# A change to a kernel

A Trainium2 kernel in Tile for eight cores. Each change is traced through the code before it is run; then its result is given, and at the end why.

## The inputs

From the reference program:

~~~python
D_MODEL = 2048
BATCH = 1
SEQ = 256
DEPTH = 1
GRID_W = 64
CTX_LEN = 256
DA_HEADS = 8
DA_HEAD_DIM = 64
DA_V = 2 * DA_HEAD_DIM
MLA_HEADS = 8
MLA_Q_RANK = 512
MLA_KV_RANK = 256
MLA_NOPE = 128
MLA_ROPE = 64
MLA_V = 128
MLA_SCALE = (MLA_NOPE + MLA_ROPE) ** -0.5
ROPE_DIM = 64
ROPE_THETA = 10000.0
FFN_HIDDEN = -(-8 * D_MODEL // (3 * 256)) * 256
Q_BLOCK = 128
EPS = 1e-6
DA_Q_W = DA_HEADS * 2 * DA_HEAD_DIM
DA_K_W = DA_HEADS * 2 * DA_HEAD_DIM
DA_V_W = DA_HEADS * DA_V
_IN_SIZES = (DA_Q_W, DA_K_W, DA_V_W, MLA_Q_RANK, MLA_KV_RANK, MLA_ROPE, D_MODEL, D_MODEL)
_IN_SPLITS = tuple(sum(_IN_SIZES[:i + 1]) for i in range(len(_IN_SIZES) - 1))
IN_W = sum(_IN_SIZES)
kernel_name = "hybrid_diffattn_mla_gated_dit_block"
_drawn_inputs = setup_float32
def setup_float32(seed: int = 0) -> dict:
    key = jax.random.key(0)
    ks = jax.random.split(key, 22)
    f32 = jnp.float32
    def w(k, shape, fan_in):
        return jax.random.normal(k, shape, f32) * fan_in ** -0.5
    def gain(k, shape):
        return 1.0 + 0.02 * jax.random.normal(k, shape, f32)
    return {
        "x": jax.random.normal(ks[0], (BATCH, SEQ, D_MODEL), f32),
        "c": jax.random.normal(ks[1], (BATCH, D_MODEL), f32),
        "ctx": jax.random.normal(ks[2], (BATCH, CTX_LEN, D_MODEL), f32),
        "c_ctx": jax.random.normal(ks[3], (D_MODEL,), f32),
        "w_ada": w(ks[4], (DEPTH, D_MODEL, 6 * D_MODEL), D_MODEL),
        "b_ada": 0.01 * jax.random.normal(ks[5], (DEPTH, 6 * D_MODEL), f32),
        "norm1_g": gain(ks[6], (DEPTH, D_MODEL)),
        "norm2_g": gain(ks[7], (DEPTH, D_MODEL)),
        "w_in": w(ks[8], (DEPTH, D_MODEL, IN_W), D_MODEL),
        "da_lambda": 0.1 * jax.random.normal(ks[9], (DEPTH, 4, DA_HEAD_DIM), f32),
        "da_subln_g": gain(ks[10], (DEPTH, DA_V)),
        "mla_q_norm_g": gain(ks[11], (DEPTH, MLA_Q_RANK)),
        "mla_kv_norm_g": gain(ks[12], (DEPTH, MLA_KV_RANK)),
        "w_uq": w(ks[13], (DEPTH, MLA_Q_RANK, MLA_HEADS * (MLA_NOPE + MLA_ROPE)), MLA_Q_RANK),
        "w_ukv": w(ks[14], (DEPTH, MLA_KV_RANK, MLA_HEADS * (MLA_NOPE + MLA_V)), MLA_KV_RANK),
        "w_o_da": w(ks[15], (DEPTH, DA_HEADS * DA_V, D_MODEL), DA_HEADS * DA_V),
        "w_o_mla": w(ks[16], (DEPTH, MLA_HEADS * MLA_V, D_MODEL), MLA_HEADS * MLA_V),
        "w_out": w(ks[17], (DEPTH, D_MODEL, D_MODEL), D_MODEL),
        "w_ffn_gate": w(ks[18], (DEPTH, D_MODEL, FFN_HIDDEN), D_MODEL),
        "w_ffn_up": w(ks[19], (DEPTH, D_MODEL, FFN_HIDDEN), D_MODEL),
        "w_ffn_down": w(ks[20], (DEPTH, FFN_HIDDEN, D_MODEL), FFN_HIDDEN),
        "final_norm_g": gain(ks[21], (D_MODEL,)),
    }
def setup_float32(seed=0):
    import zlib
    import numpy as np
    out = dict(_drawn_inputs(seed))
    spreads = {}
    factors = {'b_ada': 3.789,
     'norm1_g': 8.0,
     'norm2_g': 3.873,
     'da_lambda': 8.0,
     'da_subln_g': 24.118,
     'mla_q_norm_g': 8.0,
     'mla_kv_norm_g': 8.0,
     'final_norm_g': 7.496}
    for name, (base, spread) in spreads.items():
        noise = np.random.default_rng([zlib.crc32(name.encode()), seed]).standard_normal(out[name].shape)
        drawn = base * np.exp(spread * noise) if base else spread * noise
        out[name] = __import__('jax').numpy.asarray(drawn.astype(out[name].dtype))
    for name, factor in factors.items():
        out[name] = (out[name] * factor).astype(out[name].dtype)
    return out
def setup_inputs():
    return {k: jnp.asarray(v).astype(jnp.bfloat16) for k, v in setup_float32(0).items()}
~~~

## The kernel

This version passes the check below.

~~~python
import contextlib
import numpy as np
import concourse.bass as bass
from concourse import mybir
BF = mybir.dt.bfloat16
F16 = mybir.dt.float16
F32 = mybir.dt.float32
AF = mybir.ActivationFunctionType
ALU = mybir.AluOpType
AX = mybir.AxisListType
EPS = 1e-6
MLA_SCALE = (128 + 64) ** -0.5
DA_SCALE = 64 ** -0.5
CORES = ("core_a", "core_b", "hbm")
GROUPS = [list(range(8))]
def input_shard_spec():
    return {
        "x": (None, None, CORES),
        "ctx": (None, None, CORES),
        "w_uq": (None, None, CORES),
        "w_ukv": (None, None, CORES),
        "w_o_da": (None, None, CORES),
        "w_o_mla": (None, None, CORES),
        "w_out": (None, None, CORES),
        "w_ffn_gate": (None, None, CORES),
        "w_ffn_up": (None, None, CORES),
        "w_ffn_down": (None, CORES, None),
        "norm1_g": (None, CORES),
        "norm2_g": (None, CORES),
        "final_norm_g": (CORES,),
    }
def _tables():
    t = np.arange(256)
    inv = 10000.0 ** (-np.arange(16, dtype=np.float32) / 16)
    row = (t // 64).astype(np.float32)
    col = (t % 64).astype(np.float32)
    cos = np.zeros((128, 256), np.float32)
    sin = np.zeros((128, 256), np.float32)
    rot = np.zeros((128, 128), np.float32)
    for i in range(128):
        d = i % 64
        pos = row if d < 32 else col
        f = d % 16
        cos[i] = np.cos(pos * inv[f])
        sin[i] = np.sin(pos * inv[f])
        if d % 32 < 16:
            rot[i + 16, i] = -1.0
        else:
            rot[i - 16, i] = 1.0
    return cos, sin, rot
def kernel(tc, ins, outs):
    nc = tc.nc
    out = outs[0]
    V, S, G, T = nc.vector, nc.scalar, nc.gpsimd, nc.tensor
    SP = nc.sync
    cos_np, sin_np, rot_np = _tables()
    cst = np.concatenate([np.eye(128, dtype=np.float32), cos_np, sin_np, rot_np], axis=1)
    cst = np.ascontiguousarray(cst).astype(np.float16)
    d_id = nc.inline_tensor(np.ascontiguousarray(cst[:, 0:128]), name="c_id")
    d_cst = nc.inline_tensor(np.ascontiguousarray(cst[:, 128:]), name="c_cst")
    SYNC = mybir.DependencyInfo(mybir.DependencyClass.Sync, mybir.DependencyReason.DATA)
    chain = []
    def gated(inst, gate):
        if gate is not None:
            tc.add_manual_dep(inst.ins, gate.ins.name, SYNC, reason="an exchange goes first")
        return inst
    def bulk(inst, gate=None):
        gated(inst, gate)
        if len(chain) >= 3:
            tc.add_manual_dep(inst.ins, chain[-3].ins.name, SYNC, reason="keep the DMA queues short for the exchanges")
        chain.append(inst)
        return inst
    with contextlib.ExitStack() as es:
        P = es.enter_context(tc.sbuf_pool(name="P", bufs=1))
        W2 = es.enter_context(tc.sbuf_pool(name="W2", bufs=2))
        PS = es.enter_context(tc.psum_pool(name="PS", bufs=8))
        Ep = es.enter_context(tc.sbuf_pool(name="E", bufs=1))
        ET = mybir.EngineType
        es.enter_context(tc.manual_schedule(engines={ET.SP, ET.PE, ET.Activation, ET.DVE, ET.Pool}))
        def ps(shape, dt=F32):
            return PS.tile(shape, dt, tag="ps", name="ps")
        class Exchange:
            def __init__(self, dsts):
                self.dsts, self.i, self.incs = dsts, 0, []
                self.cc = es.enter_context(contextlib.ExitStack())
                self.h = self.cc.enter_context(tc.collective(replica_groups=GROUPS, shared_outs=dsts, sems=len(dsts)))
            def send(self, src, **pat):
                n_ = len(self.incs)
                pat = pat or dict(repeat="R p f -> S p R f")
                self.incs.append(self.h.remote_dma_broadcast_einops(self.dsts[n_], src, remote_sem=self.h.sems[n_], **pat))
            def wait(self, n=None):
                end = len(self.incs) if n is None else self.i + n
                while self.i < end:
                    self.h.wait_inc(self.h.sems[self.i], self.incs[self.i], acquire=[self.dsts[self.i]])
                    self.i += 1
            def close(self):
                self.wait()
                self.cc.close()
        pid_sp = SP.partition_id()
        xo = P.tile([128, 4, 256], BF, name="xo")
        for i, n_ in ((2, "x"), (0, "ctx")):
            S.dma_start(out=xo[:, i:i + 2, :], in_=ins[n_][0].rearrange("(t p) c -> p t c", p=128))
        id16 = P.tile([128, 128], F16, name="id16")
        S.dma_start(out=id16[:], in_=d_id[:, :])
        stgc = P.tile([32, 128], BF, name="stgc")
        G.dma_start(out=stgc[0:16, :], in_=ins["c"][0, :].rearrange("(k p) -> k p", p=128))
        G.dma_start(out=stgc[16:32, :], in_=ins["c_ctx"][:].rearrange("(k p) -> k p", p=128))
        stgb = P.tile([14, 128], BF, name="stgb")
        S.dma_start(out=stgb[12:14, :], in_=ins["norm1_g"][0, :].rearrange("(b p) -> b p", p=128))
        ssa = P.tile([128, 8, 4], F32, name="ssa")
        hT = Ep.tile([128, 2, 2, 8, 256], F16, name="hT", offset=86528)
        lata = Ep.tile([128, 2, 8, 256], F16, name="lata", offset=102912)
        omla = P.tile([128, 8, 256], BF, name="omla")
        odaa = P.tile([128, 8, 256], BF, name="odaa")
        ma = Ep.tile([128, 2, 8, 256], BF, name="ma", offset=57344)
        ua = P.tile([128, 2, 8, 257], BF, name="ua")
        sta2 = P.tile([128, 8, 2], F32, name="sta2")
        xa = Exchange([ssa[:]] + [hT[:, i // 2, i % 2] for i in range(4)] + [lata[:, 1], lata[:, 0], omla[:], odaa[:], ma[:, 0], ma[:, 1], ua[:, 0], ua[:, 1], sta2[:]])
        stg = P.tile([9, 128], BF, name="stg")
        mhalf = P.tile([128, 4], F32, name="mhalf")
        V.memset(mhalf[:], -0.5)
        onesb = P.tile([128, 1], BF, name="onesb")
        V.memset(onesb[:], 1.0)
        ones32 = P.tile([128, 128], F32, name="ones32")
        V.memset(ones32[:], 1.0)
        wd5 = Ep.tile([128, 2048], BF, name="wd5", offset=65536)
        V.memset(wd5[64:128, :], 0.0)
        hh = P.tile([128, 6, 256], BF, name="hh")
        V.memset(hh[64:128, 5, :], 0.0)
        for dst, src in (
            (stg[0:2, :], ins["norm2_g"][0, :].rearrange("(b p) -> b p", p=128)),
            (stg[2:3, :], ins["da_subln_g"][0:1, :]),
            (stg[3:7, :], ins["mla_q_norm_g"][0, :].rearrange("(s p) -> s p", p=128)),
            (stg[7:9, :], ins["mla_kv_norm_g"][0, :].rearrange("(s p) -> s p", p=128)),
        ):
            G.dma_start(out=dst, in_=src)
        w_ada, w_in = ins["w_ada"], ins["w_in"]
        def ada_load(j, off, gate=None, at=0):
            t = Ep.tile([128, 16, 256], BF, name=f"ada{j}", offset=off)
            for h in range(2):
                bulk(SP.dma_start(
                    out=t[:, 8 * h:8 * h + 8, :],
                    in_=w_ada[0, 1024 * h:1024 * h + 1024, bass.ds(pid_sp * 256 + j * 2048, 256)].rearrange("(k p) c -> p k c", p=128),
                ), gate if h == at else None)
            return t
        def win_load(name, c0, stride, n, off, gate=None, halves=None):
            t = Ep.tile([128, 16, n], BF, name=name, offset=off)
            halves = halves or (2 if n > 128 else 1)
            for h in range(halves):
                r = 2048 // halves
                bulk(SP.dma_start(
                    out=t[:, 16 // halves * h:16 // halves * (h + 1), :],
                    in_=w_in[0, r * h:r * (h + 1), bass.ds(pid_sp * stride + c0, n)].rearrange("(k p) c -> p k c", p=128),
                ), gate if h == 0 else None)
            return t
        ada = {}
        ada[1] = ada_load(1, 0)
        SP.dma_start(
            out=stgb[0:12, :],
            in_=ins["b_ada"][0, :].rearrange("(j c) -> j c", j=6)[:, bass.ds(pid_sp * 256, 256)].rearrange("j (b p) -> j b p", p=128),
        )
        def to_columns(rows, n, name):
            pv = ps([128, n], BF)
            T.transpose(pv[:], rows[:], ident[0:n, 0:n])
            v = P.tile([128, n], F32, name=name)
            V.tensor_copy(v[:], pv[:])
            return v
        ident = P.tile([128, 128], BF, name="ident")
        V.tensor_copy(ident[:], id16[:])
        ssx = P.tile([128, 4], F32, name="ssx")
        def own_stats(i):
            junk = W2.tile([128, 256], BF, name="junk")
            return V.scalar_tensor_tensor(junk[:], xo[:, i, :], 1.0, xo[:, i, :], op0=ALU.mult, op1=ALU.mult, accum_out=ssx[:, i:i + 1])
        def warm(n):
            p = ps([128, 256])
            for _ in range(n):
                T.matmul(p[:], ident[:], xo[:, 0, :], start=True, stop=True)
        for i in (2, 3, 0, 1):
            stats_done = own_stats(i)
        vecc = to_columns(stgc, 32, "vecc")
        cth = P.tile([128, 32], F32, name="cth")
        S.activation(cth[:], vecc[:], AF.Tanh, scale=0.5)
        xa.send(ssx[:])
        xa.wait()
        ada[0] = ada_load(0, 8192, stats_done)
        wlat = win_load("wlat", 3072, 128, 128, 40960)
        csil = P.tile([128, 16, 2], F16, name="csil")
        cs2 = P.tile([128, 32], F32, name="cs2")
        V.scalar_tensor_tensor(cs2[:], cth[:], 1.0, vecc[:], op0=ALU.add, op1=ALU.mult)
        V.tensor_scalar(csil[:].rearrange("p k s -> p s k"), cs2[:].rearrange("p (s k) -> p s k", s=2), 0.5, None, op0=ALU.mult)
        def ada_mv(j, n):
            pp = [ps([128, 2]) for _ in range(2)]
            for k in range(16):
                for b in range(2):
                    T.matmul(pp[b][:, 0:n], ada[j][:, k, b * 128:(b + 1) * 128], csil[:, k, 0:n], start=(k == 0), stop=(k == 15))
            return pp
        msx = P.tile([128, 4], F32, name="msx")
        V.tensor_reduce(msx[:], ssa[:].rearrange("p r t -> p t r"), axis=AX.X, op=ALU.add)
        V.tensor_scalar(msx[:], msx[:], 1.0 / 2048, EPS, op0=ALU.mult, op1=ALU.add)
        rsx = P.tile([128, 4], F32, name="rsx")
        G.tensor_tensor(rsx[:], msx[:], mhalf[:], op=ALU.pow)
        vecb = to_columns(stgb, 14, "vecb")
        bada, g1n = vecb[:, 0:12].rearrange("p (j b) -> p j b", j=6), vecb[:, 12:14]
        modm = P.tile([128, 2, 2, 2], F32, name="modm")
        bt = P.tile([128, 2], F32, name="bt")
        V.tensor_scalar(bt[:], bada[:, 1, :], 1.0, None, op0=ALU.add)
        pp = ada_mv(1, 2)
        dgx = P.tile([128, 4, 128], F16, name="dgx")
        for i in (2, 3, 0, 1):
            V.tensor_scalar(dgx[:, i, :], id16[:], rsx[:, i:i + 1], None, op0=ALU.mult)
        for b in range(2):
            V.tensor_scalar(modm[:, :, 0, b], pp[b][:, 0:2], bt[:, b:b + 1], g1n[:, b:b + 1], op0=ALU.add, op1=ALU.mult)
        pt = [ps([128, 512]) for _ in range(2)]
        for i in (2, 3, 0, 1):
            for b in range(2):
                T.matmul(pt[b][:, i * 128:(i + 1) * 128], xo[:, i, b * 128:(b + 1) * 128], dgx[:, i, :], start=True, stop=True)
        pp = ada_mv(0, 2)
        for b in range(2):
            V.tensor_scalar(modm[:, :, 1, b], pp[b][:, 0:2], bada[:, 0, b:b + 1], None, op0=ALU.add)
        hb = Ep.tile([128, 2, 2, 256], F16, name="hb", offset=113664)
        for st in range(2):
            src = [pt[b][:, (1 - st) * 256:(1 - st) * 256 + 256] for b in range(2)]
            V.tensor_scalar(hb[:, st, 0, :], src[0], modm[:, st, 0, 0:1], modm[:, st, 1, 0:1], op0=ALU.mult, op1=ALU.add)
            hb_done = S.activation(hb[:, st, 1, :], src[1], AF.Identity, bias=modm[:, st, 1, 1:2], scale=modm[:, st, 0, 1:2])
        for i in range(4):
            xa.send(hb[:, i // 2, i % 2, :])
        xa.wait()
        wk = win_load("wk", 1024, 128, 128, 45056, hb_done, 2)
        wuqr = Ep.tile([128, 4, 192], BF, name="wuqr", offset=125440)
        bulk(SP.dma_start(out=wuqr[:], in_=ins["w_uq"][0].rearrange("(s p) c -> p s c", p=128)))
        wukvr = Ep.tile([128, 2, 256], BF, name="wukvr", offset=127488)
        SP.dma_start(out=wukvr[:], in_=ins["w_ukv"][0].rearrange("(s p) c -> p s c", p=128))
        warm(18)
        vecg = to_columns(stg, 9, "vecg")
        g2n, gda, gql, gkl = vecg[:, 0:2], vecg[:, 2:3], vecg[:, 3:7], vecg[:, 7:9]
        gda8 = P.tile([128, 1], F32, name="gda8")
        V.tensor_scalar(gda8[:], gda, 0.8, None, op0=ALU.mult)
        def proj(w, c0, m, st):
            p = ps([128, 256])
            for b in range(2):
                for R in range(8):
                    T.matmul(p[0:m, :], w[:, 2 * R + b, c0:c0 + m], hT[:, st, b, R, :], start=(b == 0 and R == 0), stop=(b == 1 and R == 7))
            return p
        lat = Ep.tile([128, 2, 256], F16, name="lat", offset=117760)
        kT = Ep.tile([128, 512], F16, name="kT", offset=118784)
        qT = Ep.tile([128, 256], F16, name="qT", offset=122880)
        vda = Ep.tile([128, 4, 128], BF, name="vda", offset=119808)
        p = proj(wlat, 0, 128, 0)
        S.copy(lat[:, 1, :], p[:])
        p = proj(wlat, 0, 128, 1)
        lat_done = V.tensor_copy(lat[:, 0, :], p[:])
        xa.send(lat[:, 1, :])
        xa.send(lat[:, 0, :])
        xa.wait()
        cstt = P.tile([128, 640], F16, name="cstt")
        bulk(SP.dma_start(out=cstt[:], in_=d_cst[:, :]), lat_done)
        cosT, sinT, rot = cstt[:, 0:256], cstt[:, 256:512], cstt[:, 512:640]
        wuq = P.tile([128, 4, 192], F16, name="wuq")
        wukv = P.tile([128, 2, 256], F16, name="wukv")
        wv = win_load("wv", 2048, 128, 128, 49152)
        wga = win_load("wga", 3904, 256, 256, 69632)
        wq = win_load("wq", 0, 128, 128, 53248)
        lamr = P.tile([128, 4, 64], BF, name="lamr")
        SP.dma_start(out=lamr[:], in_=ins["da_lambda"][0:1, :, :].broadcast_to([128, 4, 64]))
        gfr = P.tile([128, 256], BF, name="gfr")
        SP.dma_start(out=gfr[:], in_=ins["final_norm_g"][:].rearrange("(o c) -> o c", o=1).broadcast_to([128, 256]))
        wgb = win_load("wgb", 3904 + 2048, 256, 256, 77824)
        womla = P.tile([128, 8, 256], BF, name="womla")
        bulk(SP.dma_start(out=womla[:], in_=ins["w_o_mla"][0, :, :].rearrange("(k p) c -> p k c", p=128)))
        woda = P.tile([128, 8, 256], BF, name="woda")
        bulk(SP.dma_start(out=woda[:], in_=ins["w_o_da"][0, :, :].rearrange("(k p) c -> p k c", p=128)))
        wout = P.tile([128, 16, 256], BF, name="wout")
        for h in range(2):
            bulk(SP.dma_start(out=wout[:, 8 * h:8 * h + 8, :], in_=ins["w_out"][0, 1024 * h:1024 * h + 1024, :].rearrange("(k p) c -> p k c", p=128)))
        ada[2] = ada_load(2, 0)
        ada[4] = ada_load(4, 8192)
        def rope_raw(psrc, m):
            raw = W2.tile([128, 256], F16, name="rraw", bufs=3)
            S.copy(raw[0:m, :], psrc)
            return raw
        def rope_rot(raw, m):
            pr = ps([128, 256])
            T.matmul(pr[0:m, :], rot[0:m, 0:m], raw[0:m, :], start=True, stop=True)
            return pr[0:m, :]
        def rope_mix(dst, pa, pr, m):
            t1 = W2.tile([128, 256], F32, name="rt1")
            t2 = W2.tile([128, 256], F32, name="rt2")
            V.tensor_tensor(t1[0:m, :], pa, cosT[0:m, :], op=ALU.mult)
            V.tensor_tensor(t2[0:m, :], pr, sinT[0:m, :], op=ALU.mult)
            V.tensor_tensor(dst, t1[0:m, :], t2[0:m, :], op=ALU.add)
        latx = lata[:, 1]
        for i in range(4):
            V.tensor_scalar(wuq[:, i, :], wuqr[:, i, :], gql[:, i:i + 1], None, op0=ALU.mult)
        pkx, pkc = ps([128, 256]), ps([128, 256])
        for h in range(2):
            for st, p in ((0, pkx), (1, pkc)):
                for k in range(8 * h, 8 * h + 8):
                    T.matmul(p[:], wk[:, k, :], hT[:, st, k % 2, k // 2, :], start=(k == 0), stop=(k == 15))
        rawk = rope_raw(pkx[:], 128)
        S.copy(kT[:, 0:256], pkc[:])
        for i in range(2):
            S.activation(wukv[:, i, :], wukvr[:, i, :], AF.Copy, scale=gkl[:, i:i + 1])
        skv = Ep.tile([128, 2, 2, 256], BF, name="sqkv", offset=113664)
        V.tensor_tensor(skv[:], lata[:, :, 4:6, :], lata[:, :, 4:6, :], op=ALU.mult)
        pqr = ps([64, 256])
        for i in range(4):
            T.matmul(pqr[:], wuq[:, i, 128:192], latx[:, i, :], start=(i == 0), stop=(i == 3))
        rawq = rope_raw(pqr[:], 64)
        pqn = ps([128, 256])
        for i in range(4):
            T.matmul(pqn[:], wuq[:, i, 0:128], latx[:, i, :], start=(i == 0), stop=(i == 3))
        qn = Ep.tile([128, 256], F16, name="qn", offset=123392)
        S.copy(qn[:], pqn[:])
        pst = ps([128, 4])
        for t in range(4):
            for i in range(2):
                T.matmul(pst[:, t:t + 1], skv[:, t // 2, i, (t % 2) * 128:(t % 2) * 128 + 128], onesb[:], start=(i == 0), stop=(i == 1))
        msl = P.tile([128, 6], F32, name="msl")
        rl = P.tile([128, 6], F32, name="rl")
        V.tensor_scalar(msl[:, 2:6], pst[:], 1.0 / 256, EPS, op0=ALU.mult, op1=ALU.add)
        G.tensor_tensor(rl[:, 2:6], msl[:, 2:6], mhalf[:, 0:4], op=ALU.pow)
        kr = Ep.tile([64, 512], F16, name="kr", offset=124416)
        V.tensor_copy(kr[:, 0:256], lata[0:64, 0, 6, :])
        prkr = rope_rot(latx[:, 6, :], 64)
        rope_mix(kr[:, 256:512], latx[0:64, 6, :], prkr, 64)
        vml = Ep.tile([128, 4, 128], BF, name="vml", offset=120832)
        kn = Ep.tile([128, 512], F16, name="kn", offset=121856)
        ktks = []
        for t in range(4):
            pkv = ps([128, 256])
            for i in range(2):
                T.matmul(pkv[:], lata[:, t // 2, 4 + i, (t % 2) * 128:(t % 2) * 128 + 128], wukv[:, i, :], start=(i == 0), stop=(i == 1))
            ktk = W2.tile([128, 128], F16, name="ktk", bufs=4)
            V.tensor_scalar(ktk[:], pkv[:, 0:128], rl[:, 2 + t:3 + t], None, op0=ALU.mult)
            S.activation(vml[:, t, :], pkv[:, 128:256], AF.Copy, scale=rl[:, 2 + t:3 + t])
            ktks.append(ktk)
        pr = rope_rot(rawq, 64)
        qr = Ep.tile([64, 256], F16, name="qr", offset=123904)
        rope_mix(qr[:], rawq[0:64, :], pr, 64)
        prk = rope_rot(rawk, 128)
        sq = Ep.tile([128, 4, 256], BF, name="sqq", offset=111104)
        S.activation(sq[:], latx[:, 0:4, :], AF.Square)
        def smax_exp(psc, scale):
            mx = W2.tile([128, 1], F32, name="mx", bufs=6)
            V.tensor_reduce(mx[:], psc[:], axis=AX.X, op=ALU.max)
            nb = W2.tile([128, 1], F32, name="nb", bufs=6)
            V.tensor_scalar(nb[:], mx[:], scale, -1.0, op0=ALU.mult, op1=ALU.mult)
            pe = W2.tile([128, 512], BF, name="pe", bufs=6)
            sm = W2.tile([128, 1], F32, name="sm", bufs=6)
            S.activation(pe[:], psc[:], AF.Exp, bias=nb[:], scale=scale, accum_out=sm[:])
            return pe, sm
        def smax_diag(sm, extra):
            r = W2.tile([128, 1], F32, name="rr", bufs=6)
            V.reciprocal(r[:], sm[:])
            dg = W2.tile([128, 128], BF, name="dg", bufs=6)
            if extra is None:
                V.tensor_scalar(dg[:], ident[:], r[:], None, op0=ALU.mult)
            else:
                V.tensor_scalar(dg[:], ident[:], r[:], extra[:], op0=ALU.mult, op1=ALU.mult)
            return dg
        def transpose_probs(parts, name, off):
            aT = Ep.tile([128, 4, 256], BF, name=name, offset=off)
            for h in range(2):
                pa = ps([128, 2, 256])
                for kk in range(2):
                    kt = 2 * h + kk
                    for t in range(2):
                        for i, (pe, dg) in enumerate(parts[t]):
                            T.matmul(pa[:, kk, t * 128:(t + 1) * 128], pe[:, kt * 128:(kt + 1) * 128], dg[:],
                                     start=(i == 0), stop=(i == len(parts[t]) - 1))
                if h == 0:
                    V.tensor_copy(aT[:, 0:2, :], pa[:])
                else:
                    S.copy(aT[:, 2:4, :], pa[:])
            return aT
        def vproj(i):
            p = ps([128, 128])
            st, t = (1, i) if i < 2 else (0, i - 2)
            for b in range(2):
                for R in range(8):
                    T.matmul(p[:], hT[:, st, b, R, t * 128:(t + 1) * 128], wv[:, 2 * R + b, :], start=(b == 0 and R == 0), stop=(b == 1 and R == 7))
            return p
        tg = P.tile([128, 4, 256], BF, name="tg")
        def gate(i, w, b):
            p = proj(w, b * 128, 128, 0)
            S.activation(tg[:, i, :], p[:], AF.Tanh, scale=0.5)
        def put_vda(i, p):
            S.copy(vda[:, i, :], p[:])
        put_vda(0, vproj(0))
        ptk = ps([128, 512], F16)
        for t in range(4):
            T.transpose(ptk[:, t * 128:(t + 1) * 128], ktks[t][:], id16[:])
        V.tensor_copy(kn[:], ptk[:])
        put_vda(1, vproj(1))
        pst = ps([128, 2])
        for t in range(2):
            for i in range(4):
                T.matmul(pst[:, t:t + 1], sq[:, i, t * 128:(t + 1) * 128], onesb[:], start=(i == 0), stop=(i == 3))
        V.tensor_scalar(msl[:, 0:2], pst[:], 1.0 / 512, EPS, op0=ALU.mult, op1=ALU.add)
        G.tensor_tensor(rl[:, 0:2], msl[:, 0:2], mhalf[:, 0:2], op=ALU.pow)
        rq = P.tile([128, 2], F32, name="rq")
        V.tensor_scalar(rq[:], rl[:, 0:2], MLA_SCALE, None, op0=ALU.mult)
        psm = []
        for t in range(2):
            psc = ps([128, 512])
            T.matmul(psc[:], qn[:, t * 128:(t + 1) * 128], kn[:], start=True, stop=False)
            T.matmul(psc[:], qr[:, t * 128:(t + 1) * 128], kr[:], start=False, stop=True)
            psm.append(psc)
        rope_mix(kT[:, 256:512], rawk[:], prk, 128)
        em = [smax_exp(psm[t], rq[:, t:t + 1]) for t in range(2)]
        dm = [smax_diag(em[t][1], None) for t in range(2)]
        put_vda(2, vproj(2))
        put_vda(3, vproj(3))
        pq = proj(wq, 0, 128, 0)
        raw = rope_raw(pq[:], 128)
        aT = transpose_probs([[(em[t][0], dm[t])] for t in range(2)], "aTm", 127488)
        pr = rope_rot(raw, 128)
        rope_mix(qT[:], raw[:], pr, 128)
        gate(0, wga, 0)
        po = ps([128, 256])
        for kt in range(4):
            T.matmul(po[:], vml[:, kt, :], aT[:, kt, :], start=(kt == 0), stop=(kt == 3))
        oml = P.tile([128, 256], BF, name="oml")
        V.tensor_copy(oml[:], po[:])
        xa.send(oml[:])
        def da_scores(t):
            r = []
            for s in range(2):
                psc = ps([128, 512])
                T.matmul(psc[:], qT[64 * s:64 * s + 64, t * 128:(t + 1) * 128], kT[64 * s:64 * s + 64, :], start=True, stop=True)
                r.append(psc)
            return r
        ed = [smax_exp(p, DA_SCALE) for t in range(2) for p in da_scores(t)]
        gate(1, wga, 1)
        lprod = P.tile([128, 2, 64], F32, name="lprod")
        lr = lamr[:].rearrange("p (a b) d -> p a b d", b=2)
        V.tensor_tensor(lprod[:], lr[:, :, 0, :], lr[:, :, 1, :], op=ALU.mult)
        lsum = P.tile([128, 2], F32, name="lsum")
        V.tensor_reduce(lsum[:], lprod[:], axis=AX.X, op=ALU.add)
        lexp = P.tile([128, 2], F32, name="lexp")
        S.activation(lexp[:], lsum[:], AF.Exp)
        nlam = P.tile([128, 1], F32, name="nlam")
        V.scalar_tensor_tensor(nlam[:], lexp[:, 1:2], -0.2, lexp[:, 0:1], op0=ALU.add, op1=ALU.subtract)
        dd = [smax_diag(ed[i][1], nlam if i % 2 else None) for i in range(4)]
        gate(2, wgb, 0)
        p3 = ps([128, 256])
        def gate3(b):
            for R in range(8):
                T.matmul(p3[:], wgb[:, 2 * R + b, 128:256], hT[:, 0, b, R, :], start=(b == 0 and R == 0), stop=(b == 1 and R == 7))
        gate3(0)
        aT = transpose_probs([[(ed[2 * t][0], dd[2 * t]), (ed[2 * t + 1][0], dd[2 * t + 1])] for t in range(2)], "aTd", 125440)
        gate3(1)
        S.activation(tg[:, 3, :], p3[:], AF.Tanh, scale=0.5)
        msd = P.tile([128, 2], F32, name="msd")
        pos = []
        for t in range(2):
            po = ps([128, 128])
            for kt in range(4):
                T.matmul(po[:], aT[:, kt, t * 128:(t + 1) * 128], vda[:, kt, :], start=(kt == 0), stop=(kt == 3))
            junk = W2.tile([128, 128], BF, name="junk2")
            S.activation(junk[:], po[:], AF.Square, accum_out=msd[:, t:t + 1])
            pos.append(po)
        V.tensor_scalar(msd[:], msd[:], 1.0 / 128, EPS, op0=ALU.mult, op1=ALU.add)
        rsd = P.tile([128, 2], F32, name="rsd")
        G.tensor_tensor(rsd[:], msd[:], mhalf[:, 0:2], op=ALU.pow)
        xa.wait()
        ons = []
        for t in range(2):
            on = W2.tile([128, 128], BF, name="on")
            V.tensor_scalar(on[:], pos[t][:], rsd[:, t:t + 1], None, op0=ALU.mult)
            ons.append(on)
        m2 = Ep.tile([128, 2, 256], F32, name="m2", offset=118784)
        def merge_b(b):
            pb = ps([128, 256])
            for k in range(8):
                T.matmul(pb[:], womla[:, k, b * 128:(b + 1) * 128], omla[:, k, :], start=(k == 0), stop=(k == 7))
            V.scalar_tensor_tensor(m2[:, b, :], tg[:, 2 + b, :], 1.0, pb[:], op0=ALU.add, op1=ALU.mult)
        merge_b(0)
        m1 = Ep.tile([128, 2, 256], F32, name="m1", offset=115712)
        pt = ps([128, 256], BF)
        for t in range(2):
            T.transpose(pt[:, t * 128:(t + 1) * 128], ons[t][:], ident[:])
        oda = P.tile([128, 256], BF, name="oda")
        oda_done = V.tensor_scalar(oda[:], pt[:], gda8[:], None, op0=ALU.mult)
        xa.send(oda[:])
        ada[3] = ada_load(3, 16384, oda_done, 1)
        merge_b(1)
        pt = ps([128, 2, 256], BF)
        for b in range(2):
            for t in range(2):
                T.transpose(pt[:, b, t * 128:(t + 1) * 128], xo[:, 2 + t, b * 128:(b + 1) * 128], ident[:])
        xoT = P.tile([128, 2, 256], BF, name="xoT")
        V.tensor_copy(xoT[:], pt[:])
        xa.wait()
        g1h = P.tile([128, 2], F32, name="g1h")
        A2 = P.tile([128, 2], F32, name="A2")
        u = P.tile([128, 2, 257], BF, name="u")
        pp = ada_mv(2, 1)
        for b in range(2):
            V.tensor_scalar(g1h[:, b:b + 1], pp[b][:, 0:1], bada[:, 2, b:b + 1], 0.5, op0=ALU.add, op1=ALU.mult)
        pp = ada_mv(4, 1)
        for b in range(2):
            V.tensor_scalar(A2[:, b:b + 1], pp[b][:, 0:1], bada[:, 4, b:b + 1], 1.0, op0=ALU.add, op1=ALU.add)
        V.tensor_tensor(A2[:], A2[:], g2n, op=ALU.mult)
        gA = P.tile([128, 2], F32, name="gA")
        V.tensor_tensor(gA[:], A2[:], g1h[:], op=ALU.mult)
        xoA = Ep.tile([128, 2, 256], F32, name="xoA", offset=121856)
        for b in range(2):
            V.tensor_scalar(xoA[:, b, :], xoT[:, b, :], A2[:, b:b + 1], None, op0=ALU.mult)
        wgu0 = Ep.tile([128, 16, 512], BF, name="wgu0", offset=28672)
        wgu1 = Ep.tile([128, 16, 896], BF, name="wgu1", offset=0)
        def ffn_load(tl, c0, n_, up, gate=None, hs=(0, 1)):
            w = ins["w_ffn_up"] if up else ins["w_ffn_gate"]
            for h in hs:
                bulk(SP.dma_start(
                    out=tl[:, 8 * h:8 * h + 8, up * n_:(up + 1) * n_],
                    in_=w[0, 1024 * h:1024 * h + 1024, c0:c0 + n_].rearrange("(k p) c -> p k c", p=128),
                ), gate if h == hs[0] else None)
        ffn_load(wgu0, 0, 256, 0, None, (0,))
        m = P.tile([128, 2, 256], BF, name="m")
        for b in range(2):
            pa = ps([128, 256])
            for k in range(8):
                T.matmul(pa[:], woda[:, k, b * 128:(b + 1) * 128], odaa[:, k, :], start=(k == 0), stop=(k == 7))
            V.scalar_tensor_tensor(m1[:, b, :], tg[:, b, :], 1.0, pa[:], op0=ALU.add, op1=ALU.mult)
            m_done = V.tensor_tensor(m[:, b, :], m1[:, b, :], m2[:, b, :], op=ALU.add)
            xa.send(m[:, b, :])
        xa.wait()
        ffn_load(wgu0, 0, 256, 0, m_done, (1,))
        ffn_load(wgu0, 0, 256, 1, None, (0,))
        pp = ada_mv(3, 1)
        for b in range(2):
            V.tensor_scalar(u[:, b, 256:257], pp[b][:, 0:1], bada[:, 3, b:b + 1], None, op0=ALU.add)
        x1 = Ep.tile([128, 2, 256], F32, name="x1", offset=123904)
        sx = Ep.tile([128, 2, 256], BF, name="sx", offset=125952)
        pws = [ps([128, 256]) for _ in range(2)]
        for b in range(2):
            for o in range(2):
                for R in range(8):
                    T.matmul(pws[o][:], wout[:, 2 * R + b, o * 128:(o + 1) * 128], ma[:, b, R, :], start=(b == 0 and R == 0), stop=(b == 1 and R == 7))
                if b == 1:
                    u_done = V.scalar_tensor_tensor(u[:, o, 0:256], pws[o][:], gA[:, o:o + 1], xoA[:, o, :], op0=ALU.mult, op1=ALU.add)
                    V.scalar_tensor_tensor(x1[:, o, :], pws[o][:], g1h[:, o:o + 1], xoT[:, o, :], op0=ALU.mult, op1=ALU.add)
                    xa.send(u[:, o, :])
                    S.activation(sx[:, o, :], x1[:, o, :], AF.Square)
        ffn_load(wgu0, 0, 256, 1, u_done, (1,))
        ffn_load(wgu1, 256, 448, 0)
        ffn_load(wgu1, 256, 448, 1)
        wd = Ep.tile([128, 5, 2048], BF, name="wd", offset=45056)
        for i in range(5):
            bulk(SP.dma_start(out=wd[:, i, :], in_=ins["w_ffn_down"][0, 128 * i:128 * i + 128, :]))
        bulk(SP.dma_start(out=wd5[0:64, :], in_=ins["w_ffn_down"][0, 640:704, :]))
        ada[5] = ada_load(5, 86528)
        def row_sums(sqt, name):
            pst = ps([128, 2])
            for t in range(2):
                for b in range(2):
                    T.matmul(pst[:, t:t + 1], sqt[:, b, t * 128:(t + 1) * 128], onesb[:], start=(b == 0), stop=(b == 1))
            dst = P.tile([128, 2], F32, name=name)
            V.tensor_copy(dst[:], pst[:])
            return dst
        def row_rstd(sta, name):
            sr = P.tile([128, 2], F32, name=name + "r")
            V.tensor_reduce(sr[:], sta[:].rearrange("p r t -> p t r"), axis=AX.X, op=ALU.add)
            V.tensor_scalar(sr[:], sr[:], 1.0 / 2048, EPS, op0=ALU.mult, op1=ALU.add)
            rr = P.tile([128, 2], F32, name=name + "rr")
            G.tensor_tensor(rr[:], sr[:], mhalf[:, 0:2], op=ALU.pow)
            return rr
        st2 = row_sums(sx, "st2")
        xa.send(st2[:])
        warm(16)
        xa.close()
        x1h = Ep.tile([128, 2, 256], BF, name="x1h", offset=121856)
        x1l = Ep.tile([128, 2, 256], BF, name="x1l", offset=122880)
        V.tensor_copy(x1h[:], x1[:])
        V.tensor_tensor(x1l[:], x1[:], x1h[:], op=ALU.subtract)
        wg5 = Ep.tile([128, 16, 128], BF, name="wg5", offset=111360)
        def ffn_half(p, i, up, b):
            for R in range(8):
                k = 2 * R + b
                if i < 2:
                    w = wgu0[:, k, up * 256 + i * 128:up * 256 + i * 128 + 128]
                elif i < 5:
                    c = up * 448 + (i - 2) * 128
                    w = wgu1[:, k, c:c + 128]
                else:
                    w = wg5[:, k, :]
                T.matmul(p[:], w, ua[:, b, R, :], start=(b == 0 and R == 0), stop=(b == 1 and R == 7))
        rb = Ep.tile([128, 256], F32, name="rb", offset=126976)
        def ffn_evac(i, pg, pu):
            bg = W2.tile([128, 2], F32, name="bg")
            zg = W2.tile([128, 256], F32, name="zg")
            sg = W2.tile([128, 256], F32, name="sg")
            zu = W2.tile([128, 256], F32, name="zu")
            V.tensor_copy(bg[:, 0:1], pg[:, 256:257])
            V.tensor_tensor(zg[:], pg[:, 0:256], rb[:], op=ALU.mult)
            if i < 5:
                S.activation(sg[:], zg[:], AF.Silu, bias=bg[:, 0:1])
                V.tensor_copy(bg[:, 1:2], pu[:, 256:257])
                V.tensor_tensor(zu[:], pu[:, 0:256], rb[:], op=ALU.mult)
                V.scalar_tensor_tensor(hh[:, i, :], zu[:], bg[:, 1:2], sg[:], op0=ALU.add, op1=ALU.mult)
            else:
                S.activation(sg[64:128, :], zg[0:64, :], AF.Silu, bias=bg[0:64, 0:1])
                V.scalar_tensor_tensor(hh[0:64, 5, :], zg[64:128, :], bg[64:128, 0:1], sg[64:128, :], op0=ALU.add, op1=ALU.mult)
        acc = {(i, up): ps([128, 257]) for i in range(2) for up in range(2)}
        for b in range(2):
            for i in range(2):
                ffn_half(acc[i, 0], i, 0, b)
        r2 = row_rstd(sta2, "n2")
        dgf = W2.tile([128, 2, 128], F32, name="dgf", bufs=1)
        for t in range(2):
            V.tensor_scalar(dgf[:, t, :], ident[:], r2[:, t:t + 1], None, op0=ALU.mult)
        for i in range(2):
            for b in range(2):
                ffn_half(acc[i, 1], i, 1, b)
        prb = ps([128, 256])
        for t in range(2):
            T.matmul(prb[:, t * 128:(t + 1) * 128], ones32[:], dgf[:, t, :], start=True, stop=True)
        V.tensor_copy(rb[:], prb[:])
        ffn_evac(0, acc[0, 0], acc[0, 1])
        ffn_evac(1, acc[1, 0], acc[1, 1])
        mids = [[ps([128, 257]) for _ in range(2)] for _ in range(3)]
        for up in range(2):
            for i in range(2, 5):
                for b in range(2):
                    ffn_half(mids[i - 2][up], i, up, b)
                if up == 1:
                    if i == 2:
                        V.tensor_copy(wg5[:, :, 0:64], wgu1[:, :, 384:448])
                        V.tensor_copy(wg5[:, :, 64:128], wgu1[:, :, 832:896])
                    ffn_evac(i, mids[i - 2][0], mids[i - 2][1])
        p = ps([128, 257])
        for b in range(2):
            ffn_half(p, 5, 0, b)
        ffn_evac(5, p, p)
        PIECES = ((0, 128), (128, 64), (192, 64))
        dra, ya, sta, ygs, osb, dps = [], [], [], [], [], []
        for i, (lo, n) in enumerate(PIECES):
            dra.append(Ep.tile([128, 8, 2 * n], BF, name=f"dra{i}", offset=94720 + 32 * lo))
            dps.append(Ep.tile([128, 8, 2 * n], BF, name=f"dp{i}", offset=69632 + 32 * lo))
            ya.append(Ep.tile([n, 8, 256], BF, name=f"ya{i}", offset=4096 * i))
            osb.append(Ep.tile([n, 2048], BF, name=f"osb{i}", offset=12288 + 4096 * i))
            ygs.append(P.tile([n, 256], BF, name=f"yg{i}"))
            sta.append(P.tile([n, 8, 2], F32, name=f"sta3{i}"))
        rstd = [None] * len(PIECES)
        xc = Exchange([dra[0][:], dra[1][:], sta[0][:], ya[0][:], sta[1][:], ya[1][:], dra[2][:], sta[2][:], ya[2][:]])
        g2v = P.tile([128, 2], F32, name="g2v")
        dg2 = P.tile([128, 2, 128], F16, name="dg2")
        def down(i, g0, g1):
            lo, n = PIECES[i]
            per = 512 // n
            ng = 16 // per
            dflat = dps[i][:].rearrange("p s f -> p (s f)")
            for g in range(g0, g1):
                if i == 0 and g == 0:
                    pds = [ps([128, 128]) for _ in range(4)]
                    for ks in (range(5), (5,)):
                        for o in range(4):
                            for k in ks:
                                w = wd[:, k, o * 128:(o + 1) * 128] if k < 5 else wd5[:, o * 128:(o + 1) * 128]
                                T.matmul(pds[o][:], w, hh[:, k, lo:lo + n], start=(k == 0), stop=(k == 5))
                    for o in range(4):
                        (V.tensor_copy if o % 2 == 0 else S.copy)(dflat[:, o * 128:(o + 1) * 128], pds[o][:])
                    continue
                halves = 2 if g == ng - 1 else 1
                pd = [ps([128, 512 // halves]) for _ in range(halves)]
                for q in range(per):
                    dst = pd[q * halves // per][:, (q % (per // halves)) * n:(q % (per // halves) + 1) * n]
                    o = g * per + q
                    for k in range(6):
                        w = wd[:, k, o * 128:(o + 1) * 128] if k < 5 else wd5[:, o * 128:(o + 1) * 128]
                        T.matmul(dst, w, hh[:, k, lo:lo + n], start=(k == 0), stop=(k == 5))
                if g < ng - 1:
                    (V.tensor_copy if g % 2 == 0 else S.copy)(dflat[:, g * 512:(g + 1) * 512], pd[0][:])
                else:
                    S.copy(dflat[:, g * 512:g * 512 + 256], pd[0][:])
                    V.tensor_copy(dflat[:, g * 512 + 256:(g + 1) * 512], pd[1][:])
            if g1 == ng:
                xc.send(dps[i][:], rearrange="R p S f -> S p R f")
        def total_res(i):
            lo, n = PIECES[i]
            pq = [ps([n, 128]) for _ in range(2)]
            for b in range(2):
                T.matmul(pq[b][:], x1h[:, b, lo:lo + n], ident[:], start=True, stop=False)
                T.matmul(pq[b][:], x1l[:, b, lo:lo + n], ident[:], start=False, stop=False)
            return pq
        def total(i, pq):
            lo, n = PIECES[i]
            st = P.tile([n, 2], F32, name=f"st3{i}")
            for b in range(2):
                for R in range(8):
                    T.matmul(pq[b][:], dra[i][:, R, b * n:(b + 1) * n], dg2[:, b, :], start=False, stop=(R == 7))
                junk = W2.tile([128, 256], BF, name="junk")
                S.activation(junk[0:n, 0:128], pq[b][:], AF.Square, accum_out=st[:, b:b + 1])
                yg_done = V.tensor_tensor(ygs[i][:, b * 128:(b + 1) * 128], pq[b][:], gfr[0:n, b * 128:(b + 1) * 128], op=ALU.mult)
            xc.send(st[:])
            xc.send(ygs[i][:])
            return yg_done
        def scale(i):
            n = PIECES[i][1]
            sr = P.tile([n, 1], F32, name=f"sr3{i}")
            V.tensor_reduce(sr[:], sta[i][:].rearrange("p r t -> p (r t)"), axis=AX.X, op=ALU.add)
            V.tensor_scalar(sr[:], sr[:], 1.0 / 2048, EPS, op0=ALU.mult, op1=ALU.add)
            rr = P.tile([n, 1], F32, name=f"rr3{i}")
            G.tensor_tensor(rr[:], sr[:], mhalf[0:n, 0:1], op=ALU.pow)
            rstd[i] = rr
        def store(i):
            lo, n = PIECES[i]
            yflat = ya[i][:].rearrange("p r c -> p (r c)")
            V.tensor_scalar(osb[i][:, 0:1600], yflat[:, 0:1600], rstd[i][:], None, op0=ALU.mult)
            S.activation(osb[i][:, 1600:2048], yflat[:, 1600:2048], AF.Copy, scale=rstd[i][:])
            return lambda gate: gated(SP.dma_start(out=out[0, lo:lo + n, :], in_=osb[i][:]), gate)
        down(0, 0, 4)
        pp = ada_mv(5, 1)
        for b in range(2):
            V.tensor_scalar(g2v[:, b:b + 1], pp[b][:, 0:1], bada[:, 5, b:b + 1], None, op0=ALU.add)
        for b in range(2):
            V.tensor_scalar(dg2[:, b, :], id16[:], g2v[:, b:b + 1], None, op0=ALU.mult)
        xc.wait()
        down(1, 0, 2)
        total(0, total_res(0))
        xc.wait(1)
        xc.wait(1)
        scale(0)
        xc.wait(1)
        down(2, 0, 1)
        total(1, total_res(1))
        down(2, 1, 2)
        store(0)(None)
        xc.wait(1)
        scale(1)
        xc.wait(1)
        pq = total_res(2)
        xc.wait(1)
        put = store(1)
        put(total(2, pq))
        xc.wait(1)
        scale(2)
        xc.close()
        store(2)(None)
~~~

## The check

Each version is built for the chip and then run in the instruction-level simulator with its race detector on. The run must end, and the outputs must be finite and agree with the reference within bounds. A version can fail by a data race, a semaphore race, a deadlock, NaN or inf, wrong values, a read of memory that it has not written, or a refusal by the build. The simulator fills memory that was never written with NaN and refuses most reads of bytes that still belong to an earlier tile. Tile gives a tile its slot at its first write; tiles of one tag take their slots in the order in which the code first writes them, while other ready work may be reordered; a deadlock over slots is found when the kernel is built. The race detector takes semaphore waits and drains, with what follows from them, as order. Queue order serves between TensorE's matmuls and transposes, except in the row-tile case below; on another engine it does not order a compute instruction's write after an earlier compute instruction's read, whatever the distance. It also counts as data races, when nothing orders them, two engines on one PSUM bank and 32-partition quadrant, reads included; two matmuls from different row tiles of one tiling mode into one bank and quadrant; and two Pool instructions in which different Q7 cores both read or both write the same 16 partitions, the cores being counted from each operand's start partition. A wait on an engine's compute instruction covers its earlier compute instructions. Most reads of SBUF or PSUM bytes last written under another tensor's name are refused, padding included.

## Change 1, to the kernel above

~~~diff
--- before.py
+++ after.py
@@ -566,10 +566,8 @@
             rr = P.tile([128, 2], F32, name=name + "rr")
             G.tensor_tensor(rr[:], sr[:], mhalf[:, 0:2], op=ALU.pow)
             return rr
-        st2 = row_sums(sx, "st2")
-        xa.send(st2[:])
-        warm(16)
-        xa.close()
+        warm(10)
+        xa.wait(1)
         x1h = Ep.tile([128, 2, 256], BF, name="x1h", offset=121856)
         x1l = Ep.tile([128, 2, 256], BF, name="x1l", offset=122880)
         V.tensor_copy(x1h[:], x1[:])
@@ -606,6 +604,10 @@
         for b in range(2):
             for i in range(2):
                 ffn_half(acc[i, 0], i, 0, b)
+            if b == 0:
+                xa.wait(1)
+                xa.send(row_sums(sx, "st2")[:])
+        xa.close()
         r2 = row_rstd(sta2, "n2")
         dgf = W2.tile([128, 2, 128], F32, name="dgf", bufs=1)
         for t in range(2):
~~~

### Trace

1. The diff by hunk.
 - Hunk 1 removes `st2 = row_sums(sx, "st2")`, its send, `warm(16)` and `xa.close()`. It puts `warm(10)` and `xa.wait(1)` there, ahead of the `x1h`/`x1l` writes.
 - Hunk 2, inside the loop `for b in range(2)` over `acc[i, 0]`, adds for b = 0 an `xa.wait(1)` and a send of `row_sums(sx, "st2")`. After the loop it adds `xa.close()`. Touched: semaphores 11, 12 and 13, `ua`, `sta2`, `sx`, `st2`, tag "ps".

2. Exchange counters. Destinations: 0 `ssa`, 1–4 `hT`, 5–6 `lata`, 7 `omla`, 8 `odaa`, 9–10 `ma`, 11 `ua[:, 0]`, 12 `ua[:, 1]`, 13 `sta2`. After the two `m` sends, `xa.wait()` leaves i = 11 with 11 entries in `incs`. The two `u` sends make 13.
 - First `xa.wait(1)`: end = 12, waits on semaphore 11, i = 12.
 - Second: end = 13, waits on semaphore 12, i = 13.
 - The send has n_ = 13, so it targets `sta2[:]` with semaphore 13.
 - `close()` calls `wait()` with end = 14 and waits on semaphore 13.
 Every index matches its payload; `st2` [128,2] matches one rank's part of [128,8,2].

3. Can one semaphore be met by the wrong increments? A fast peer may send `st2` while this core still waits for `ua[:, 1]`. That send raises semaphore 13 only. Semaphores 11 and 12 each get one broadcast per core. No mixing.

4. Is `ua` read before it arrives? `ffn_half(acc[i, 0], i, 0, 0)` reads `ua[:, 0, R, :]`, R = 0..7, 257 columns each: exactly the range acquired by wait 11. The b = 1 trip comes after the acquire of `ua[:, 1]`. Later `up = 1` calls follow both. Remote writes into `ua[:, 1]` during the b = 0 matmuls fall in a different 8*257-element range. Were tracking to treat `ua` as a whole, the second acquire would merely wait for the b = 0 matmuls, which need nothing from it.

5. Can cores wait on each other in a circle? Both `u` sends precede wait 11 on every core. Send 13 needs `st2`, made from `sx` by TensorE and VectorE after the b = 0 matmuls. Those need `ua[:, 0]` and `wgu0`, whose loads are queued earlier and gated by `u_done`, the first `chain` entries and the release of older bytes. Wait 13 stands after send 13. `row_rstd(sta2, "n2")` stands after the close. No arrow returns.

6. PSUM slots. First-write order is now the warm tile, `acc[0,0]`, `acc[1,0]`, `pst`, `acc[0,1]`, `acc[1,1]`, `prb`. The greatest number of live tiles is the four accumulators plus `pst` and `prb`, six of eight, and `pst` is freed by its `V.tensor_copy`. VectorE ahead of that copy holds only `x1h`, `x1l`, neither of which needs a later matmul. The slots do not lock up.

7. Does `pst` break the open groups of `acc[0,0]` and `acc[1,0]`? By the Trainium skill's PSUM page a `first_mm` matmul clears bits over the 2 KiB bank holding its output. Each tile of the pool is padded to its own bank, so the clear in `pst` leaves those partial sums alone. Within `pst`, column 0's group ends before column 1 starts. VectorE reads `pst` while TensorE fills other banks: no collision.

8. Does something overwrite `sx` before its later read? `sx` is at 125952–126976. `x1h` spans 121856–122880, `x1l` 122880–123904, `x1` 123904–125952, and `rb` starts at 126976. None overlaps, and `rb` is written after `prb` anyway.

9. The removed block also stood between the `u` computation and the `x1h` write over `xoA` (121856–123904). Is that write-after-read still ordered on VectorE? `V.tensor_copy(x1h[:], x1[:])` reads both halves of `x1`. The last `x1` write is issued after the last `xoA` read, and a wait on it covers earlier VectorE instructions. `x1l` reads `x1h` besides. This closes without the removed waits.

10. `warm(10)` writes an unread tile from `ident` and `xo`, both long written. `close()` moving later still precedes `xc`, whose `dra`/`ya` tiles are written long after. Sums and order of accumulation are unchanged, so values stay equal.

11. Weighing: the riskiest new access is the b = 0 matmuls' read of `ua[:, 0]` while `ua[:, 1]` is in flight. The line `self.h.wait_inc(self.h.sems[self.i], self.incs[self.i], acquire=[self.dsts[self.i]])` with i = 11 closes it. Counters, slots and bytes all hold; a pass is forecast.

Verdict before the run: it passes the check (chance of passing: 91 in 100).

### Result

The version passed the check.

## Why change 1 passed

A near version failed with a data race:

~~~text
concourse.bass_interp.WorkerRaceCondition: Worker process crashed during simulation: 1 (exit code 1), 2 (exit code 1), 3 (exit code 1), 4 (exit code 1), 5 (exit code 1), 6 (exit code 1), 7 (exit code 1), 8 (exit code 1)
Worker 1 raised bass_rust.RaceCondition: Multi-core race on ua_126: prior op issued by core 0, current op issued by core 0 (detected on core 0)
READ(ua_126) without proper synchronization with prior op WRITE(ua_126) that updates collective_11_88 to 2, but this READ only waited on collective_11_88 >= 0.
[cut]
~~~

From that version to this one:

~~~diff
--- before.py
+++ after.py
@@ -568,4 +568,5 @@
             return rr
         warm(10)
+        xa.wait(1)
         x1h = Ep.tile([128, 2, 256], BF, name="x1h", offset=121856)
         x1l = Ep.tile([128, 2, 256], BF, name="x1l", offset=122880)
@@ -605,6 +606,7 @@
                 ffn_half(acc[i, 0], i, 0, b)
             if b == 0:
+                xa.wait(1)
                 xa.send(row_sums(sx, "st2")[:])
-                xa.close()
+        xa.close()
         r2 = row_rstd(sta2, "n2")
         dgf = W2.tile([128, 2, 128], F32, name="dgf", bufs=1)
~~~

The riskiest place is the first trip of the gate loop: for `b == 0`, `ffn_half(acc[i, 0], i, 0, b)` reads `ua[:, 0, R, :]` while peers may still be pushing it. The first moved `xa.wait(1)`, placed before the loop, declares the count of semaphore 11 with `acquire=[self.dsts[self.i]]`, and `self.dsts[11]` is `ua[:, 0]`. The settled rule on `wait_inc` decides: called as it is here, it runs nothing on an engine and binds this core's later reads and writes of the acquired buffer. So the line must stand before the reads in code order.

In the near version no `xa.wait(1)` preceded the loop. `xa.close()`, which calls `wait()`, came inside `if b == 0`, after the first-trip reads. The message fits: a READ of `ua_126` waited only for `collective_11_88 >= 0` while a write raises it to 2, the amount one sender adds. The message does not name the instructions; the pair is likely a `b = 0` matmul and core 0's own `u` broadcast.

The second `xa.wait(1)` declares the count of semaphore 12 for `ua[:, 1]` before the `b = 1` reads. Neither declaration holds the send of `st2` itself; that send comes after the arrival of `ua[:, 0]` only because the matmuls of `row_sums` stand behind the `b = 0` matmuls in TensorE's order. `close()` declares the count of semaphore 13 before `row_rstd(sta2, "n2")` reads `sta2`.

On a chip. No chip run of this version is shown, and a pass in the simulator leaves that open.

The trace in hindsight. The forecast was right. Step 4 decided it, matching wait 11 to the range read in the first trip. Step 5 is false in part: it has the `wgu0` loads that those matmuls need "gated by `u_done`". They read the `up = 0` columns, whose second half is gated by `m_done`; `u_done` gates `ffn_load(wgu0, 0, 256, 1, u_done, (1,))`, the `up = 1` columns. Its "first `chain` entries" is loose too: `bulk` holds each load behind `chain[-3]`, the third entry before it. No cycle follows either way. The aside in step 4 that the second acquire "would merely wait for the `b = 0` matmuls" is loose, since the declaration itself executes nothing. The indices 11, 12, 13 and the byte ranges of step 8 recount correctly. Step 6 overcounts by one: `prb` needs `dgf`, which needs `sta2` and so the copy of `pst`, so `pst` and `prb` are never live together and its list gives five tiles, not six. The pass settles for the simulator the slot and deadlock questions of steps 5 and 6.

To carry over. When one wait for several broadcasts is split and moved among their consumers, check that each destination's `wait_inc` stands, in code order, before the first read of that destination.
